# A change to a kernel

A Trainium2 kernel in Tile for eight cores. Each change is traced through the code before it is run; then its result is given, and at the end why.

## The inputs

From the reference program:

~~~python
D_MODEL = 1024
BATCH = 1
SEQ = 2048
DEPTH = 1
CHUNK = 64
CONV_CH = 512
CONV_HEADS = 8
CONV_WIDTH = 31
SSM_CH = 512
SSM_GROUP_CH = 16
SSM_GROUPS = SSM_CH // SSM_GROUP_CH
SSM_STATE = 64
D_MIX = CONV_CH + SSM_CH
D_IN = 2 * CONV_CH + SSM_CH
N_EXPERTS = 64
TOP_K = 8
N_ROUTE_GROUPS = 8
TOPK_ROUTE_GROUPS = 4
D_EXPERT = 256
ROUTED_SCALE = 2.5
MOE_BLOCK = 128
NORM_EPS = 1e-6
kernel_name = 'hymba_conformer_s5_moe_block'
_drawn_inputs = setup_float32
def setup_float32(seed: int = 0) -> dict:
    key = jax.random.key(0)
    ks = iter(jax.random.split(key, 40))
    f32 = jnp.float32
    def nrm(shape, scale):
        return jax.random.normal(next(ks), shape, f32) * scale
    def gain(shape):
        return 1.0 + nrm(shape, 0.05)
    L = DEPTH
    G, P, H = SSM_GROUPS, SSM_STATE, SSM_GROUP_CH
    inp = {}
    inp['x'] = nrm((BATCH, SEQ, D_MODEL), 1.0)
    inp['c'] = nrm((BATCH, D_MODEL), 1.0)
    inp['w_ada'] = nrm((L, D_MODEL, 6 * D_MODEL), D_MODEL ** -0.5)
    inp['b_ada'] = nrm((L, 6 * D_MODEL), 0.02)
    inp['g_pre_mix'] = gain((L, D_MODEL))
    inp['g_post_mix'] = gain((L, D_MODEL))
    inp['w_in'] = nrm((L, D_MODEL, D_IN), D_MODEL ** -0.5)
    inp['conv_w'] = nrm((L, CONV_WIDTH, 1, CONV_CH), CONV_WIDTH ** -0.5)
    inp['conv_b'] = nrm((L, CONV_CH), 0.02)
    inp['conv_ln_g'] = gain((L, CONV_CH))
    inp['conv_ln_b'] = nrm((L, CONV_CH), 0.02)
    inp['ssm_a_re'] = -0.5 + nrm((L, G, P), 0.01)
    inp['ssm_a_im'] = jnp.broadcast_to(jnp.pi * jnp.arange(P, dtype=f32), (L, G, P)) + nrm((L, G, P), 0.01)
    inp['ssm_log_dt'] = jax.random.uniform(next(ks), (L, G), f32, minval=math.log(0.001), maxval=math.log(0.1))
    inp['ssm_b_re'] = nrm((L, G, P, H), (2 * H) ** -0.5)
    inp['ssm_b_im'] = nrm((L, G, P, H), (2 * H) ** -0.5)
    inp['ssm_c_re'] = nrm((L, G, H, P), (2 * P) ** -0.5)
    inp['ssm_c_im'] = nrm((L, G, H, P), (2 * P) ** -0.5)
    inp['ssm_d'] = nrm((L, SSM_CH), 1.0)
    inp['ssm_w_glu'] = nrm((L, SSM_CH, SSM_CH), SSM_CH ** -0.5)
    inp['ssm_b_glu'] = nrm((L, SSM_CH), 0.02)
    inp['g_out_conv'] = gain((L, CONV_CH))
    inp['g_out_ssm'] = gain((L, SSM_CH))
    inp['w_out'] = nrm((L, D_MIX, D_MODEL), D_MIX ** -0.5)
    inp['g_pre_ffn'] = gain((L, D_MODEL))
    inp['g_post_ffn'] = gain((L, D_MODEL))
    inp['w_router'] = nrm((L, D_MODEL, N_EXPERTS), D_MODEL ** -0.5)
    inp['b_router'] = nrm((L, N_EXPERTS), 0.01)
    inp['we_gate'] = nrm((L, N_EXPERTS, D_MODEL, D_EXPERT), D_MODEL ** -0.5)
    inp['we_up'] = nrm((L, N_EXPERTS, D_MODEL, D_EXPERT), D_MODEL ** -0.5)
    inp['we_down'] = nrm((L, N_EXPERTS, D_EXPERT, D_MODEL), D_EXPERT ** -0.5)
    inp['ws_gate'] = nrm((L, D_MODEL, D_EXPERT), D_MODEL ** -0.5)
    inp['ws_up'] = nrm((L, D_MODEL, D_EXPERT), D_MODEL ** -0.5)
    inp['ws_down'] = nrm((L, D_EXPERT, D_MODEL), D_EXPERT ** -0.5)
    return inp
def setup_float32(seed=0):
    import zlib
    import numpy as np
    out = dict(_drawn_inputs(seed))
    spreads = {}
    factors = {'ssm_a_re': 5.791, 'ssm_b_glu': 2.85}
    for name, (base, spread) in spreads.items():
        noise = np.random.default_rng([zlib.crc32(name.encode()), seed]).standard_normal(out[name].shape)
        drawn = base * np.exp(spread * noise) if base else spread * noise
        out[name] = __import__('jax').numpy.asarray(drawn.astype(out[name].dtype))
    for name, factor in factors.items():
        out[name] = (out[name] * factor).astype(out[name].dtype)
    return out
def setup_inputs():
    return {k: jnp.asarray(v).astype(jnp.bfloat16) for k, v in setup_float32(0).items()}
~~~

## The kernel

This version passes the check below. Parts that the changes do not touch are left out, as marked.

~~~python
import math
import numpy as np
from concourse import bass, mybir
from concourse.libnrt import PhysicalAddress, get_dma_mask_from_physical, logical_to_physical_core_id
F32 = mybir.dt.float32
F16 = mybir.dt.float16
BF = mybir.dt.bfloat16
I32 = mybir.dt.int32
ACT = mybir.ActivationFunctionType
ALU = mybir.AluOpType
AX = mybir.AxisListType
ALL8 = [list(range(8))]
CORES = ("core_a", "core_b", "hbm")
EPS = 1e-6
def input_shard_spec():
    return {
        "w_ada": (None, None, CORES),
        "b_ada": (None, CORES),
        "ssm_a_re": (None, CORES, None),
        "ssm_a_im": (None, CORES, None),
        "ssm_log_dt": (None, CORES),
        "ssm_b_re": (None, CORES, None, None),
# ... lines 23 to 27 left out
class Mem:
    def __init__(self, pool, cap):
        self.pool, self.cap, self.used, self.slots, self.ph, self.n = pool, cap, [], {}, (0, 0), 0
        self.top = 0
    def place(self, size, ph):
        late = 94 * 1024
        lows = (0, late, 158 * 1024) if ph[1] < 0.5 else (158 * 1024, 142 * 1024, 126 * 1024, late, 0) if ph[1] < 1 else (late, 0) if ph[1] < 2 or ph[0] > 4 else (0,)
        off = next((s for s in (self.fit(size, ph, low) for low in lows) if s + size <= self.cap), None)
        assert off is not None, ("sbuf full", size, ph)
        self.used.append((off, size, ph))
        self.top = max(self.top, off + size)
        return off
    def fit(self, size, ph, off):
        for o, z, p in sorted(u for u in self.used if u[2][0] <= ph[1] and ph[0] <= u[2][1]):
            if o - off >= size:
                break
            off = max(off, o + z)
        return off
    def reserve(self, name, size, off, ph):
        self.slots[name] = ([off], size, [0])
        self.used.append((off, size, ph))
    def hold(self, name, size, ph, bufs=1):
        self.slots[name] = ([self.place(size, ph) for _ in range(bufs)], size, [0])
    def tile(self, shape, dt, name, ph=None, tag=None, bufs=1):
        size = int(np.prod(shape[1:])) * (4 if dt in (F32, I32) else 2)
        size = -(-size // 32) * 32
        ph = ph or self.ph
        key = tag or name
        if key not in self.slots:
            self.slots[key] = ([self.place(size, ph) for _ in range(bufs)], size, [0])
        offs, sz, cnt = self.slots[key]
        assert size <= sz, key
        off = offs[cnt[0] % len(offs)]
        cnt[0] += 1
        self.n += 1
        return self.pool.tile(shape, dt, name="%s_%d" % (name, self.n), offset=off)
class View:
    def __init__(self, mem):
        self.mem, self.ph = mem, (0, 2)
    def tile(self, shape, dt, name, ph=None, tag=None, bufs=1):
        return self.mem.tile(shape, dt, name, ph or self.ph, tag, bufs)
def make_consts(nc, pool):
    c = {}
    ones = pool.tile([128, 128], F32, name="ones_f")
    nc.vector.memset(ones[:], 1.0)
    ident = pool.tile([128, 128], F32, name="ident_f")
    nc.gpsimd.affine_select(out=ident[:], in_=ones[:], pattern=[[-1, 128]], compare_op=ALU.is_equal,
                            fill=0.0, base=0, channel_multiplier=1)
    ident16 = pool.tile([128, 128], F16, name="ident16")
    identb = pool.tile([128, 128], BF, name="identb")
    nc.vector.tensor_copy(identb[:], ident[:])
    nc.vector.tensor_copy(ident16[:], ident[:])
    ones16 = pool.tile([128, 128], F16, name="ones16")
    nc.vector.memset(ones16[:], 1.0)
    mean16 = pool.tile([128, 128], F16, name="mean16")
    nc.vector.memset(mean16[:], 1.0 / 512)
    sel8 = pool.tile([8, 8, 128], F16, name="sel8", ph=(0, 2))
# ... lines 85 to 88 left out
    c["rank_d"] = nc.inline_tensor(np.tile(np.arange(8, dtype=np.float32)[:, None, None], (1, 128, 1)), name="rank_col")
# ... lines 90 to 92 left out
def kernel(tc, ins, outs):
    nc = tc.nc
    pid = nc.partition_id()
    V, S, G, T = nc.vector, nc.scalar, nc.gpsimd, nc.tensor
    with tc.sbuf_pool(name="sb", bufs=1) as sb, \
            tc.psum_pool(name="ps", bufs=1) as ps, \
            tc.tile_pool(name="dr", bufs=1, space=bass.MemoryType.DRAM) as dr:
# ... lines 100 to 103 left out
        for name, size, ph, bufs in [("wo", 16384, (0.5, 2), 1), ("oo", 8192, (2, 2), 1), ("x2", 8192, (2, 5), 1), ("h2", 4096, (2, 3.1), 1),
                                     ("wg", 4096, (0.5, 1), 1), ("wgp", 4096, (1, 1), 1), ("mhl", 3072, (1, 2), 1), ("Gf", 2048, (1, 5), 1),
                                     ("Gm", 2048, (1, 2), 1), ("A2", 2048, (1, 2), 1), ("B2", 2048, (1, 2), 1), ("gb", 2048, (0.5, 2), 3),
                                     ("gB", 2048, (1, 2), 1), ("a", 2048, (1, 2), 1), ("x", 4096, (0, 2), 1), ("junk", 2048, (0, 2), 1)]:
            keep.hold(name, size, ph, bufs)
        C = make_consts(nc, keep)
        x2 = keep.tile([128, 2, 1024], F32, name="x2", ph=(2, 5))
        h2 = keep.tile([128, 2, 1024], F16, name="h2", ph=(2, 3.1))
        C["yacc"] = dr.tile([2176, 1024], BF, name="yacc")
        mixer(tc, nc, pid, ins, C, keep, ps, dr, x2, h2)
        moe(tc, nc, pid, ins, outs, C, keep, ps, dr, x2, h2)
def rsq(nc, out, ss, n, tmp, first=None):
    V = nc.vector
    t, u = tmp[:, 0], tmp[:, 1]
    (first or V).tensor_scalar(t, ss, 1.0 / n, EPS, op0=ALU.mult, op1=ALU.add)
    V.tensor_scalar(u.bitcast(I32), t.bitcast(I32), 1, None, op0=ALU.arith_shift_right)
    V.tensor_scalar(t, t, 0.5, None, op0=ALU.mult)
    V.tensor_scalar(out.bitcast(I32), u.bitcast(I32), -1.0, 1597463007.0, op0=ALU.mult, op1=ALU.add)
    for _ in range(2):
        V.tensor_tensor(u, out, out, op=ALU.mult)
        V.tensor_tensor(u, u, t, op=ALU.mult)
        V.scalar_tensor_tensor(out, u, 1.5, out, op0=ALU.subtract, op1=ALU.mult)
class After:
    def __init__(self, tc, eng, first):
        self.tc, self.eng, self.first = tc, eng, first
    def __getattr__(self, name):
        f = getattr(self.eng, name)
        def call(*args, **kw):
            r = f(*args, **kw)
            self.tc.add_manual_dep(r.ins, self.first.ins.name,
                                   mybir.DependencyInfo(mybir.DependencyClass.NoSync, mybir.DependencyReason.DATA), reason="order")
            return r
        return call
def mm(ps, name="mm"):
    return ps.tile([128, 512], F32, name=name, tag="mm", bufs=6)
def mm16(ps):
    return ps.tile([128, 1024], F16, name="mmh", tag="mm", bufs=6)
def load_perm(nc, t, src):
    for r in range(8):
        nc.sync.dma_start(t[16 * r:16 * r + 16, :], src[64 * r:64 * r + 64].rearrange("(g h) -> h g", h=16),
                            allow_slow_non_contiguous=True)
def mixer(tc, nc, pid, ins, C, keep, ps, dr, x2, h2):
    V, S, G, T = nc.vector, nc.scalar, nc.gpsimd, nc.tensor
    P = View(keep)
    P.ph = (0, 2)
    TWO_PI = 6.2831850
    MAGIC = 12582912.0
    id16, idb = C["ident16"], C["identb"]
    D = nc.sync.dma_start
    cc = P.tile([128, 8], BF, name="cc", ph=(0, 0.8))
    D(cc[:], ins["c"][0, :].rearrange("(k p) -> p k", p=128), allow_slow_non_contiguous=True)
    cw = P.tile([31, 512], BF, name="cw", ph=(0, 0.8))
    D(cw[:], ins["conv_w"][0, :, 0, :])
    x = P.tile([128, 2, 1024], BF, name="x")
    nc.scalar.dma_start(x[:], ins["x"][0, bass.ds(pid * 256, 256), :].rearrange("(p i) d -> p i d", i=2))
    xh = P.tile([32, 1024], BF, name="xh", ph=(0, 0.3))
    hs = nc.snap((pid * 256 + 2016) % 2048)
    nc.scalar.dma_start(xh[:], ins["x"][0, bass.ds(hs, 32), :])
    wada = P.tile([128, 8, 768], BF, name="wada", ph=(0, 0.3))
    for k in range(4):
        D(wada[:, 2 * k:2 * k + 2, :], ins["w_ada"][0, 256 * k:256 * k + 256, :].rearrange("(k p) n -> p k n", p=128))
    bada = P.tile([1, 768], BF, name="bada", ph=(0, 0.3))
    D(bada[:], ins["b_ada"][0:1, :])
    raw1 = P.tile([128, 4, 16], BF, name="raw1", ph=(0, 0.9))
    raw2 = P.tile([128, 4, 16], BF, name="raw2", ph=(0, 0.9))
# ... lines 169 to 173 left out
    cin1 = P.tile([64, 128], BF, name="cin1", ph=(0, 0.9))
    cin2 = P.tile([64, 128], BF, name="cin2", ph=(0, 0.9))
# ... lines 176 to 180 left out
    g1 = P.tile([8, 128], BF, name="g1", ph=(0, 0.8))
    D(g1[:], ins["g_pre_mix"][0, :].rearrange("(k p) -> k p", p=128))
    wins = P.tile([128, 8, 512], BF, name="wins", ph=(0, 0.8))
    wing = P.tile([128, 8, 1024], BF, name="wing", ph=(0, 0.8))
    for k in range(2):
        D(wins[:, 4 * k:4 * k + 4, :], ins["w_in"][0, 512 * k:512 * k + 512, 1024:1536].rearrange("(k p) n -> p k n", p=128))
    dsk = P.tile([16, 4], BF, name="dsk", ph=(0, 1))
    D(dsk[:], ins["ssm_d"][0, :].rearrange("(g h) -> h g", h=16), allow_slow_non_contiguous=True)
    vec = P.tile([16, 128], BF, name="vec", ph=(0, 0.8))
    for i, nm in enumerate(["conv_b", "conv_ln_g", "conv_ln_b", "g_out_conv"]):
        D(vec[4 * i:4 * i + 4, :], ins[nm][0, :].rearrange("(k p) -> k p", p=128))
    vmask = P.tile([128, 1], F32, name="vmask", ph=(0, 0.8))
    C["rank"] = keep.tile([128, 1], F32, name="rank", ph=(0, 4))
    D(C["rank"][:], C["rank_d"][bass.ds(pid, 1), :, :].rearrange("a p o -> (a p) o"))
    D(vmask[:], C["mask_d"][bass.ds(pid, 1), :, :].rearrange("a p o -> (a p) o"))
    identE = P.tile([128, 128, 32], BF, name="identE", ph=(0, 1))
    ie = G.tensor_copy(identE[:], idb[:].unsqueeze(2).to_broadcast([128, 128, 32]))
    GE = After(tc, G, ie)
    pA = P.tile([8, 128], BF, name="pA", ph=(0, 1))
    for hf in range(2):
        GE.dma_start(pA[0:4, 64 * hf:64 * hf + 64], ins["ssm_a_re"][0])
        GE.dma_start(pA[4:8, 64 * hf:64 * hf + 64], ins["ssm_a_im"][0])
    ldt = P.tile([4, 1], BF, name="ldt", ph=(0, 1))
    GE.dma_start(ldt[:], ins["ssm_log_dt"][0, :].unsqueeze(1))
    ptb = ps.tile([128, 1024], BF, name="ptb", tag="trb", bufs=2)
    for j in range(4):
        tl_ = T.transpose(ptb[:, 32 + 32 * j:63 + 32 * j], cw[:, 128 * j:128 * j + 128], idb[0:31, 0:31])
    wc = P.tile([128, 4, 32], BF, name="wc", ph=(0, 1))
    V.memset(wc[:], 0.0)
    V.tensor_scalar(wc[:, :, 0:31], ptb[:, 32:160].rearrange("p (j k) -> p j k", k=32)[:, :, 0:31], 0.5, None, op0=ALU.mult)
    def diag(j, eng):
        dg = P.tile([128, 128, 32], BF, name="dg", ph=(0, 1), tag="dg", bufs=2)
        return dg, eng.tensor_tensor(dg[:], identE[:], wc[:, j, :].unsqueeze(1).to_broadcast([128, 128, 32]), op=ALU.mult)
    zt = P.tile([128, 1024], BF, name="zt", ph=(0, 0.9))
    G.memset(zt[:], 0.0)
    kk = P.tile([128, 18], F32, name="kk", ph=(0, 1))
    G.iota(kk[:, 0:9], pattern=[[1, 9]], base=0, channel_multiplier=0, allow_small_or_imprecise_dtypes=True)
    G.iota(kk[:, 9:18], pattern=[[-1, 9]], base=8, channel_multiplier=0, allow_small_or_imprecise_dtypes=True)
    sc = P.tile([128, 8], F32, name="silu_c", ph=(0, 0.8))
    S.activation(sc[:], cc[:], ACT.Silu)
    sc16 = P.tile([128, 8], F16, name="silu_c16", ph=(0, 0.8))
    V.tensor_copy(sc16[:], sc[:])
    mrow = P.tile([1, 768], F32, name="mrow", ph=(0, 0.3))
    pta, ptc = mm(ps), mm(ps)
    TA = After(tc, T, tl_)
# ... lines 226 to 230 left out
    mall = keep.tile([8, 768], F32, name="mall", ph=(0, 1))
# ... lines 232 to 234 left out
    junk = P.tile([128, 1024], F16, name="junk")
    ss = P.tile([128, 4], F32, name="ss", ph=(0, 0.8))
    V.memset(ss[:], 1.0)
    S.activation(junk[:], x[:, 0, :], ACT.Square, accum_out=ss[:, 0:1])
    junk2 = P.tile([128, 1024], F16, name="junk2", ph=(0, 0.3))
    j2 = After(tc, V, C["last"]).scalar_tensor_tensor(junk2[:], x[:, 1, :], 1.0, x[:, 1, :], op0=ALU.mult, op1=ALU.mult, accum_out=ss[:, 1:2])
    S.activation(junk[0:32, :], xh[:], ACT.Square, accum_out=ss[0:32, 2:3])
    rs = P.tile([128, 4], F32, name="rs", ph=(0, 0.8))
    tmp4 = P.tile([128, 2, 4], F32, name="tmp4", ph=(0, 0.8))
    rsq(nc, rs[:], ss[:], 1024, tmp4[:], After(tc, V, j2))
    xn = P.tile([128, 2, 1024], F16, name="xn", ph=(0, 0.8))
    xhn = P.tile([32, 1024], F16, name="xhn", ph=(0, 0.8))
# ... lines 247 to 258 left out
    VD, TD = After(tc, V, dgs[0][1]), After(tc, T, xl_)
    ldtw = P.tile([4, 128], BF, name="ldtw", ph=(0, 1))
    VD.tensor_copy(ldtw[:], ldt[:].to_broadcast([4, 128]))
    ptb = ps.tile([128, 1024], BF, name="ptb", tag="trb", bufs=2)
    TD.transpose(ptb[:, 0:8], pA[:], idb[0:8, 0:8])
    TD.transpose(ptb[:, 8:12], ldtw[:], idb[0:4, 0:4])
    par = P.tile([128, 12], F32, name="par", ph=(0, 1))
    V.tensor_copy(par[:], ptb[:, 0:12])
    ar, ai = par[:, 0:4], par[:, 4:8]
    dt = P.tile([128, 4], F32, name="dt", ph=(0, 1))
    S.activation(dt[:], par[:, 8:12], ACT.Exp)
    adt = P.tile([128, 4], F32, name="adt", ph=(0, 1))
    V.tensor_tensor(adt[:], ar, dt[:], op=ALU.mult)
    wss = P.tile([128, 8, 4, 128], BF, name="wss", ph=(0, 0.8))
# ... lines 273 to 281 left out
    ptb = ps.tile([128, 1024], BF, name="ptb", tag="trb", bufs=2)
    T.transpose(ptb[:, 0:8], g1[:], idb[0:8, 0:8])
    T.transpose(ptb[:, 8:24], vec[:], idb[0:16, 0:16])
    g1c = P.tile([128, 8], F32, name="g1c", ph=(0, 0.8))
    V.tensor_copy(g1c[:], ptb[:, 0:8])
    vecs = keep.tile([128, 16], F32, name="vecs", ph=(0, 2))
    V.tensor_copy(vecs[:], ptb[:, 8:24])
    sgn = P.tile([128, 1], F32, name="sgn", ph=(0, 1))
    V.memset(sgn[0:64], -1.0)
    V.memset(sgn[64:128], 1.0)
    nsgn = P.tile([128, 1], F32, name="nsgn", ph=(0, 1))
    V.tensor_scalar(nsgn[:], sgn[:], -1.0, None, op0=ALU.mult)
    kkb = kk[:].unsqueeze(1).to_broadcast([128, 4, 18])
    E = P.tile([128, 4, 18], F32, name="E", ph=(0, 1))
    V.tensor_tensor(E[:], kkb, adt[:].unsqueeze(2).to_broadcast([128, 4, 18]), op=ALU.mult)
    S.activation(E[:], E[:], ACT.Exp)
    f1 = P.tile([128, 4], F32, name="f1", ph=(0, 1))
    V.scalar_tensor_tensor(f1[:], ai, 1.0 / (2 * math.pi), dt[:], op0=ALU.mult, op1=ALU.mult)
    ph = P.tile([128, 2, 4, 18], F32, name="ph", ph=(0, 0.9))
    phr = P.tile([128, 2, 4, 18], F32, name="phr", ph=(0, 0.9))
# ... lines 302 to 306 left out
    mcol = keep.tile([128, 48], F32, name="mcol", ph=(0, 1))
    pt = ps.tile([128, 512], F32, name="pmc", tag="mm", bufs=6)
# ... lines 309 to 311 left out
    A1 = P.tile([128, 8], F32, name="A1", ph=(0, 0.8))
# ... lines 313 to 317 left out
    VH = After(tc, V, pk)
    hT = P.tile([128, 8, 288], F16, name="hT", ph=(0, 0.8))
# ... lines 320 to 328 left out
    VL = After(tc, V, hl)
    SL = After(tc, S, ha)
    Li = P.tile([128, 4, 18], F32, name="Li", ph=(0, 0.9))
    Lr = P.tile([128, 4, 18], F32, name="Lr", ph=(0, 0.9))
    VL.tensor_tensor(Li[:], E[:], ph[:, 0], op=ALU.mult)
    VL.tensor_tensor(Lr[:], E[:], ph[:, 1], op=ALU.mult)
    den = P.tile([128, 4], F32, name="den", ph=(0, 1))
    t0 = P.tile([128, 4], F32, name="t0", ph=(0, 1))
    nr = P.tile([128, 4], F32, name="nr", ph=(0, 1))
    kr = P.tile([128, 4], F32, name="kr", ph=(0, 1))
    ki = P.tile([128, 4], F32, name="ki", ph=(0, 1))
# ... lines 340 to 353 left out
    r2 = P.tile([128, 4, 16], F32, name="r2b", ph=(0, 0.9))
    VL.tensor_scalar(r2[:], raw2[:], sgn[:, 0:1], None, op0=ALU.mult)
    Bs1 = P.tile([128, 4, 16], F32, name="Bs1", ph=(0, 0.9))
    Bs2 = P.tile([128, 4, 16], F32, name="Bs2", ph=(0, 0.9))
    tb = P.tile([128, 4, 16], F32, name="tb", ph=(0, 0.9))
# ... lines 359 to 366 left out
    def cross(eng, out, pa, A, pb, B, op, nm):
        sh = [128, 4, 8, 16]
        u1 = P.tile(sh, F32, name="u1", ph=(0, 0.9), tag="u1" + nm)
        u2 = P.tile(sh, F32, name="u2", ph=(0, 0.9), tag="u2" + nm)
        for g in range(4):
            eng.tensor_tensor(u1[:, g], pa[:, g].unsqueeze(2).to_broadcast(sh[0:1] + sh[2:]), A[:, g].unsqueeze(1).to_broadcast(sh[0:1] + sh[2:]), op=ALU.mult)
            eng.tensor_tensor(u2[:, g], pb[:, g].unsqueeze(2).to_broadcast(sh[0:1] + sh[2:]), B[:, g].unsqueeze(1).to_broadcast(sh[0:1] + sh[2:]), op=ALU.mult)
        return eng.tensor_tensor(out, u1[:], u2[:], op=op)
    Vp = P.tile([128, 4, 15, 16], F16, name="Vp", ph=(0, 0.9))
    V.memset(Vp[:], 0.0)
    V2 = P.tile([128, 4, 8, 16], F16, name="V2", ph=(0, 0.9))
# ... lines 378 to 382 left out
    zs = P.tile([128, 4, 256], F16, name="zs", ph=(0.5, 1))
# ... lines 384 to 388 left out
    zall = P.tile([16, 8, 4, 256], F16, name="zall", ph=(0.5, 0.9))
# ... lines 390 to 392 left out
    wg = P.tile([128, 4, 512], BF, name="wg", ph=(0.5, 2))
    wo = P.tile([128, 8, 1024], BF, name="wo", ph=(0.5, 2))
# ... lines 395 to 397 left out
    bg = P.tile([128, 4], BF, name="bg", ph=(0.5, 2))
    gs_ = P.tile([128, 4], BF, name="gs", ph=(0.5, 2))
# ... lines 400 to 404 left out
    for gname in ("g_post_mix", "g_pre_ffn", "g_post_ffn"):
        gb = P.tile([128, 1024], BF, name="gb", ph=(0.5, 2), tag="gb", bufs=3)
# ... lines 407 to 418 left out
    def conv_in(j, T, S):
        pg = mm(ps)
        for k in range(8):
            T.matmul(pg[:, 0:288], wing[:, k, 512 + 128 * j:640 + 128 * j], hT[:, k, :], start=k == 0, stop=k == 7)
        th = P.tile([128, 288], F16, name="th", ph=(0.5, 0.8), bufs=4)
        ta = S.activation(th[:], pg[:, 0:288], ACT.Tanh, scale=0.5)
        pv = mm(ps)
        for k in range(8):
            C["vin"] = T.matmul(pv[:, 0:288], wing[:, k, 128 * j:128 * j + 128], hT[:, k, :], start=k == 0, stop=k == 7)
        V.scalar_tensor_tensor(v[:, j, :], th[:], 1.0, pv[:, 0:288], op0=ALU.add, op1=ALU.mult)
        V.tensor_scalar(v[:, j, 0:32], v[:, j, 0:32], vmask[:, 0:1], None, op0=ALU.mult)
        return ta
    v = P.tile([128, 4, 288], F16, name="v", ph=(0.5, 1))
    ta = conv_in(0, After(tc, T, zl), After(tc, S, zc))
    pidle = mm(ps)
    TI = After(tc, T, C["vin"])
    for _ in range(8):
        TI.matmul(pidle[:], idb[:], wing[:, 0, 0:512], start=True, stop=True)
    ST = After(tc, S, ta)
    ptb = ps.tile([128, 1024], BF, name="ptb", tag="trb", bufs=2)
    T.transpose(ptb[:, 0:64], cin1[:], idb[0:64, 0:64])
    T.transpose(ptb[:, 64:128], cin2[:], idb[0:64, 0:64])
    Cs1 = P.tile([128, 4, 16], F32, name="Cs1", ph=(0, 0.9))
    V.tensor_scalar(Cs1[:], ptb[:, 0:64].rearrange("p (g h) -> p g h", g=4), nsgn[:, 0:1], None, op0=ALU.mult)
    Cs2 = P.tile([128, 4, 16], F32, name="Cs2", ph=(0, 0.9))
    V.tensor_scalar(Cs2[:], ptb[:, 64:128].rearrange("p (g h) -> p g h", g=4), -1.0, None, op0=ALU.mult)
    C16 = P.tile([128, 4, 16], F16, name="C16", ph=(0, 0.9))
    V.tensor_copy(C16[:], Cs1[:])
    R1 = P.tile([128, 4, 8, 16], F16, name="R1", ph=(0.5, 1))
    R2 = P.tile([128, 4, 8, 16], F16, name="R2", ph=(0.5, 1))
    ur_, ui_ = Lr[:, :, 1:9], Li[:, :, 1:9]
    GP = After(tc, G, poke)
    GD = GP
    cross(GD, R1[:], ur_, Cs1, ui_, Cs2, ALU.add, "r")
    r2l = cross(GD, R2[:], ur_, Cs2, ui_, Cs1, ALU.subtract, "r")
    ic = P.tile([128, 256], F32, name="ic", ph=(0, 0.9))
    G.iota(ic[:], pattern=[[1, 256]], base=0, channel_multiplier=0, allow_small_or_imprecise_dtypes=True)
    f8 = P.tile([128, 4], F32, name="f8", ph=(0, 1))
    f8r = P.tile([128, 4], F32, name="f8r", ph=(0, 1))
# ... lines 458 to 461 left out
    for nm, off in (("sin", 0.0), ("cos", 0.25)):
        t = P.tile([128, 4, 256], F32, name="tab_" + nm, ph=(0, 1))
        tr = P.tile([128, 4, 256], F32, name="tabr", ph=(0.5, 0.6))
# ... lines 465 to 477 left out
    Q = P.tile([16, 240], F16, name="Q", ph=(0, 1))
    V.memset(Q[:], 0.0)
    V.tensor_copy(Q[:, 112:128], id16[0:16, 0:16])
    Q8 = P.tile([16, 8, 16], BF, name="Q8", ph=(0, 1))
    V.tensor_copy(Q8[:], idb[0:16, 0:16].unsqueeze(1).to_broadcast([16, 8, 16]))
    pd = mm(ps)
    T.matmul(pd[:, 0:4], Q8[:].rearrange("p a b -> p (a b)"), dsk[:], start=True, stop=True)
    dvec = P.tile([128, 4], F32, name="dvec", ph=(0, 1))
    V.tensor_copy(dvec[:], pd[:, 0:4])
    W1 = P.tile([128, 4, 128], F16, name="W1", ph=(0.5, 1))
    W2 = P.tile([128, 4, 128], F16, name="W2", ph=(0.5, 1))
    pw = ps.tile([128, 1024], F16, name="ptr", tag="trb", bufs=2)
# ... lines 490 to 494 left out
    Tp = P.tile([128, 4, 128], F16, name="Tp", ph=(0.5, 1))
    ptp = mm(ps)
    for g in range(4):
        vf = Vp[:, g].rearrange("p a b -> p (a b)")
        for t in range(8):
            T.matmul(ptp[:, 128 * g + 16 * t:128 * g + 16 * t + 16], vf[:, (7 - t) * 16:(7 - t) * 16 + 128], C16[:, g, :],
                     start=True, stop=True)
    for g in range(4):
        V.scalar_tensor_tensor(Tp[:, g, :], C["ident"][:], dvec[:, g:g + 1], ptp[:, 128 * g:128 * g + 128], op0=ALU.mult, op1=ALU.add)
    zv = zall[:].rearrange("h r g (c t) -> h t g r c", t=8)
    U = P.tile([128, 4, 256], F16, name="U", ph=(0.5, 1))
# ... lines 506 to 511 left out
    X1 = P.tile([128, 4, 256], F16, name="X1", ph=(1, 1))
    X2 = P.tile([128, 4, 256], F16, name="X2", ph=(1, 1))
    V.memset(X1[:, :, 0:1], 0.0)
    V.memset(X2[:, :, 0:1], 0.0)
    for gp in range(2):
        gs = slice(2 * gp, 2 * gp + 2)
        p1, p2 = mm(ps), mm(ps)
        for g in (2 * gp, 2 * gp + 1):
            o = 256 * (g % 2)
            T.matmul(p1[:, o:o + 256], W1[:, g, :], U[:, g, :], start=True, stop=True)
            pl2 = T.matmul(p2[:, o:o + 256], W2[:, g, :], U[:, g, :], start=True, stop=True)
        ra = P.tile([128, 2, 256], F32, name="ra", ph=(1, 1), tag="ra")
        rb = P.tile([128, 2, 256], F32, name="rb", ph=(1, 1), tag="rb")
# ... lines 525 to 533 left out
    wdn = P.tile([128, 8, 2, 1024], BF, name="wdn", ph=(1, 4))
    C["wdn"] = wdn
    def fetch_down(js, mark):
        G.tensor_copy(wdn[0:1, js[0]:js[-1] + 1, 0, 0:1], mark)
        for j in js:
            nc.sync.dma_start(wdn[:, j, :, :], ins["we_down"][0, bass.ds(pid + 8 * j, 1), :, :].rearrange("a (k p) n -> p (a k) n", p=128))
    fetch_down(range(4), v[0:1, 3, 284:288].unsqueeze(2))
    yc = P.tile([128, 4, 256], F16, name="yc", ph=(1, 1))
    def conv(j, dg, T):
        pt = mm(ps)
        for k in range(31):
            cl = T.matmul(pt[:, 0:256], dg[:, :, k], v[:, j, 2 + k:258 + k], start=k == 0, stop=k == 30)
        V.tensor_scalar(yc[:, j, :], pt[:, 0:256], vecs[:, j:j + 1], None, op0=ALU.add)
        return cl
    VX = After(tc, V, xl)
    cl = conv(0, dgs[0][0], After(tc, T, pl2))
    SR, TR = After(tc, S, ta), After(tc, T, cl)
    mhl = P.tile([8, 2, 768], F16, name="mhl", ph=(1, 2))
# ... lines 552 to 554 left out
    for nm, base, gname, add1 in [("Gm", 2048, "g_post_mix", 0.0), ("A2", 4096, "g_pre_ffn", 1.0), ("B2", 3072, None, 0.0),
                                  ("Gf", 5120, "g_post_ffn", 0.0)]:
        t = keep.tile([128, 1024], F16, name=nm, ph=(1, 5 if nm == "Gf" else 2))
# ... lines 558 to 560 left out
        for hf in range(2):
# ... lines 562 to 571 left out
            if gname:
                rt = P.tile([128, 512], F16, name="rt", ph=(1, 1), bufs=4)
# ... lines 574 to 578 left out
    gT = P.tile([64, 8, 256], F16, name="gT", ph=(1, 1))
    for k in range(2):
        py = mm(ps)
        ks = slice(128 * k, 128 * k + 128)
        for g in range(4):
            o = py[:, 128 * g:128 * g + 128]
            T.matmul(o, U[:, g, ks], Tp[:, g, :], start=True, stop=False)
            T.matmul(o, X1[:, g, ks], R1[:, g].rearrange("p a b -> p (a b)"), start=False, stop=False)
            rl2 = T.matmul(o, X2[:, g, ks], R2[:, g].rearrange("p a b -> p (a b)"), start=False, stop=True)
        Y = P.tile([128, 8, 4, 16], F16, name="Y", ph=(1, 1), tag="Y", bufs=2)
        S.activation(Y[:].rearrange("c t g h -> c g t h"), py[:].rearrange("c (g t h) -> c g t h", g=4, t=8), ACT.Gelu_apprx_tanh)
        pg = ps.tile([128, 1024], F16, name="ptr", tag="trb", bufs=2)
        for t in range(8):
            T.transpose(pg[0:64, 128 * t:128 * t + 128], Y[:, t].rearrange("c g h -> c (g h)"), id16[:])
        for hf in range(2):
# ... lines 594 to 599 left out
    gB = P.tile([128, 4, 256], F16, name="gB", ph=(1, 2))
# ... lines 601 to 603 left out
    wgp = P.tile([128, 4, 4, 128], BF, name="wgp", ph=(1, 2))
# ... lines 605 to 607 left out
    b = P.tile([128, 4, 256], F16, name="b", ph=(1, 2))
    bgh = P.tile([128, 4], F32, name="bgh", ph=(1, 2))
    V.tensor_scalar(bgh[:], bg[:], 0.5, None, op0=ALU.mult)
    gsf = P.tile([128, 4], F32, name="gsf", ph=(1, 2))
    V.tensor_scalar(gsf[:], gs_[:], 0.5, None, op0=ALU.mult)
    bsq = P.tile([128, 4, 256], F16, name="bsq", ph=(1, 1))
    oo = P.tile([128, 2, 1024], F32, name="oo", ph=(2, 2))
    tq = P.tile([128, 2, 4], F32, name="tq", ph=(1, 2))
    rab = P.tile([128, 4], F32, name="rab", ph=(1, 2))
# ... lines 617 to 619 left out
    dd = P.tile([128, 4, 256], F32, name="dd", ph=(1, 1))
    for j in range(4):
        V.tensor_tensor(dd[:, j, :], yc[:, j, :], pm[:, 0:256], op=ALU.subtract)
    sq = P.tile([128, 4, 256], F16, name="sq", ph=(1, 1))
# ... lines 624 to 630 left out
    for j in range(4):
# ... lines 632 to 634 left out
        sg = P.tile([128, 256], F32, name="sg", ph=(1, 1), tag="sg", bufs=4)
        S.activation(sg[:], pt[:, 0:256], ACT.Tanh, scale=0.5, bias=bgh[:, j:j + 1])
        sgs.append(sg)
    pidle = mm(ps)
    def idle(n, first):
        for _ in range(n):
            r = After(tc, T, first).matmul(pidle[:], idb[:], wo[:, 0, 0:512], start=True, stop=True)
        return r
    TD = After(tc, T, idle(4, glu))
    rl = P.tile([128, 2], F32, name="rl", ph=(1, 1))
    tmpl = P.tile([128, 2, 2], F32, name="tmpl", ph=(1, 1))
    rsq(nc, rl[:], pvv[:, 0:2], 512, tmpl[:])
    prl = mm(ps)
    dgl = P.tile([128, 2, 128], F32, name="dgl", ph=(1, 1))
    for i in range(2):
        dl = V.tensor_scalar(dgl[:, i, :], C["ident"][:], rl[:, i:i + 1], None, op0=ALU.mult)
        pr = TD.matmul(prl[:, 128 * i:128 * i + 128], C["ones"][:], dgl[:, i, :], start=True, stop=True)
    TD = After(tc, T, idle(5, pr))
    VD = After(tc, V, dl)
    for j in range(4):
        VD.scalar_tensor_tensor(b[:, j, :], sgs[j][:], 1.0, gB[:, j, :], op0=ALU.add, op1=ALU.mult)
    a = P.tile([128, 4, 256], F16, name="a", ph=(1, 2))
    asq = P.tile([128, 4, 256], F16, name="asq", ph=(1, 1))
# ... lines 658 to 660 left out
    epsc = P.tile([128, 1], F32, name="epsc2", ph=(1, 2))
    V.memset(epsc[:], EPS)
    warm = P.tile([128, 1], F32, name="warm1", ph=(2, 2))
    SQ = After(tc, S, sl_)
    SQ.activation(warm[:], epsc[:], ACT.Sqrt)
    VD = After(tc, V, dm)
    bs = P.tile([128, 4, 256], F16, name="bs", ph=(1, 2))
    for j in range(4):
        bl = VD.tensor_scalar(bs[:, j, :], b[:, j, :], gsf[:, j:j + 1], None, op0=ALU.mult)
    VD = After(tc, V, bl)
# ... lines 671 to 676 left out
    def sums(t):
        pss = ps.tile([128, 8], F32, name="pss", tag="mm", bufs=6)
        for i in range(2):
            for j in range(4):
                T.matmul(pss[:, i:i + 1], split(t, j, i), C["ones16"][:, 0:1], start=j == 0, stop=j == 3)
        return pss
    def part(t, i, hf, w0, TT):
        po = mm(ps)
        for j in range(4):
            TT.matmul(po[:], split(t, j, i), wo[:, w0 + j, 512 * hf:512 * hf + 512], start=j == 0, stop=j == 3)
        return po
# ... lines 688 to 694 left out
    def fetch_gate_up(js, mark):
        G.tensor_copy(wgu[0:1, js[0]:js[-1] + 1, 0, 0:1], mark)
        G.tensor_copy(wgu[0:1, js[0]:js[-1] + 1, 0, 256:257], mark)
        for j in js:
            for q, nm in enumerate(("we_gate", "we_up")):
                nc.sync.dma_start(wgu[:, j, :, 256 * q:256 * q + 256], ins[nm][0, bass.ds(pid + 8 * j, 1), :, :].rearrange("a (k p) n -> p (a k) n", p=128))
    C["fetch"] = fetch_gate_up
    wgu = P.tile([128, 8, 8, 512], BF, name="wgu", ph=(2, 4))
    C["wgu"] = wgu
    mark = gB[0:1, 3, 254:255]
    wsg = P.tile([128, 8, 512], BF, name="wsg", ph=(2, 3.1))
    wr = P.tile([128, 8, 64], BF, name="wr", ph=(2, 3.1))
    br = P.tile([128, 64], BF, name="br", ph=(2, 3.1))
# ... lines 708 to 717 left out
    st = P.tile([128, 8], F32, name="st", ph=(2, 2))
    ro = P.tile([128, 8], F32, name="ro", ph=(2, 2))
    def norm(c):
        V.tensor_tensor(st[:, c:c + 1], st[:, c:c + 1], st[:, c + 1:c + 2], op=ALU.add)
        r = SQ.activation(st[:, c + 1:c + 2], st[:, c:c + 1], ACT.Sqrt, scale=1.0 / 1024, bias=epsc[:])
        V.reciprocal(ro[:, c:c + 1], st[:, c + 1:c + 2])
        return ro[:, c:c + 1], r
# ... lines 725 to 730 left out
        for hf, sl in halves:
# ... lines 732 to 738 left out
        for hf, sl in halves:
# ... lines 740 to 747 left out
        for hf, sl in halves:
            V.scalar_tensor_tensor(h2[:, i, sl], oo[:, i, sl], rn2[i], rows["B2"][:, sl], op0=ALU.mult, op1=ALU.add)
    warm = P.tile([128, 1], F32, name="warm2", ph=(2, 2))
    After(tc, S, last).activation(warm[:], epsc[:], ACT.Sigmoid)
NB = 80
OWN = 16
SPILL = 5
EARLY = 4
PIECES = {4: (0, 1), **{b: (b - 3,) for b in range(5, 19)}}
def moe_consts(nc, C, P, G):
    V = nc.vector
    iv = P.tile([128, 16], I32, name="iv", ph=(3, 3.9))
    tokT = P.tile([128, 16], F16, name="tokT", ph=(3, 3.9))
    G.iota(iv[:].rearrange("p (r i) -> p r i", i=2), pattern=[[256, 8], [1, 2]], base=1, channel_multiplier=2)
    G.tensor_copy(tokT[:], iv[:])
    io128 = P.tile([128, 128], F16, name="io128", ph=(3, 3.9))
    G.iota(io128[:], pattern=[[1, 128]], base=0, channel_multiplier=0, allow_small_or_imprecise_dtypes=True)
    ltab = P.tile([128, 128, 2], F16, name="ltab", ph=(3, 3.9))
    G.tensor_scalar(ltab[:], io128[:].unsqueeze(2).to_broadcast([128, 128, 2]), 1.0, None, op0=ALU.add)
    btab = P.tile([128, 16, 128], F16, name="btab", ph=(3, 3.9))
    G.tensor_copy(btab[:], io128[:, 0:16].unsqueeze(2).to_broadcast([128, 16, 128]))
    tri = P.tile([128, 128], F16, name="tri", ph=(3, 3.9))
    G.affine_select(out=tri[:], in_=C["ones16"][:], pattern=[[1, 128]], compare_op=ALU.is_gt, fill=0.0, base=0, channel_multiplier=-1)
    G.tensor_scalar(tri[:], tri[:], 1.0, None, op0=ALU.subtract)
    d0 = P.tile([128, 8, 16], F32, name="d0", ph=(3, 3.9))
    V.memset(d0[:], 1.0)
    V.memset(d0[:, :, 0:1], 0.0)
    one8 = P.tile([128, 8], F32, name="one8", ph=(3, 4))
    V.memset(one8[:], 1.0)
    jm = P.tile([128, 8], F32, name="jm", ph=(3, 3.9))
# ... lines 778 to 780 left out
    pidx = P.tile([128, 1], I32, name="pidx", ph=(3, 3.9))
    G.iota(pidx[:], pattern=[[0, 1]], base=0, channel_multiplier=1)
    io72 = P.tile([128, NB], F32, name="io72", ph=(3, 3.9))
    G.iota(io72[:], pattern=[[1, NB]], base=0, channel_multiplier=0, allow_small_or_imprecise_dtypes=True)
    lidx = P.tile([128, 1], F32, name="lidx", ph=(3, 4))
    G.iota(lidx[:], pattern=[[0, 1]], base=2048, channel_multiplier=1, allow_small_or_imprecise_dtypes=True)
    lane0 = P.tile([128, 1], F32, name="lane0", ph=(3, 4))
    G.iota(lane0[:], pattern=[[0, 1]], base=0, channel_multiplier=1, allow_small_or_imprecise_dtypes=True)
    return tokT, io128, ltab, btab, tri, d0, one8, jm, pidx, io72, lidx, lane0
def moe(tc, nc, pid, ins, outs, C, keep, ps, dr, x2, h2):
    V, S, G, T = nc.vector, nc.scalar, nc.gpsimd, nc.tensor
    P = View(keep)
    P.ph = (3, 4)
    id16, idf, idb = C["ident16"], C["ident"], C["identb"]
    yacc, wgu, wdn = C["yacc"], C["wgu"], C["wdn"]
    wsg, wr, br = C["wsg"], C["wr"], C["br"]
    hall = dr.tile([2048, 1024], F16, name="hall")
    gall = P.tile([8, 8, 2, 128], F16, name="gall", ph=(2, 3.9))
# ... lines 799 to 804 left out
    h2T = P.tile([128, 8, 256], F16, name="h2T", ph=(3, 3.1))
    for k in range(8):
        pq = ps.tile([128, 1024], F16, name="ptr", tag="trb", bufs=2)
# ... lines 808 to 815 left out
    score = P.tile([128, 2, 64], F32, name="score", ph=(3, 3.1))
    sg = S.activation(score[:].rearrange("p i e -> p (i e)"), pl[:, 0:128], ACT.Sigmoid)
    SK = After(tc, S, sg)
    mTs = P.tile([128, 2, 256], F16, name="mTs", ph=(3, 5))
    shared = []
    for f in range(2):
# ... lines 822 to 826 left out
        sils = P.tile([128, 256], F32, name="sils%d" % f, ph=(3, 3.2))
        SK.activation(sils[:], pgs[:, 0:256], ACT.Silu)
        shared.append((sils, pus))
    bia = P.tile([128, 2, 64], F32, name="bia", ph=(3, 3.1))
    V.tensor_tensor(bia[:], score[:], br[:].unsqueeze(1).to_broadcast([128, 2, 64]), op=ALU.add)
    mx = P.tile([128, 16, 8], F32, name="mx", ph=(3, 3.1))
# ... lines 833 to 835 left out
    gsc = P.tile([128, 16], F32, name="gsc", ph=(3, 3.1))
    V.tensor_tensor(gsc[:], mx[:, :, 0], mx[:, :, 1], op=ALU.add)
    gmx = P.tile([128, 16], F32, name="gmx", ph=(3, 3.1))
    gneg = P.tile([128, 16], F32, name="gneg", ph=(3, 3.1))
# ... lines 840 to 844 left out
    top = P.tile([128, 2, 8], F32, name="top", ph=(3, 3.1))
    rep = P.tile([128, 2, 64], F32, name="rep", ph=(3, 3.1))
# ... lines 847 to 850 left out
    ssum = P.tile([128, 4], F32, name="ssum", ph=(3, 3.1))
# ... lines 852 to 855 left out
    gate = P.tile([128, 2, 8, 8], F16, name="gate", ph=(3, 3.1))
    gT64 = P.tile([64, 2, 128], F16, name="gT64", ph=(3, 3.1))
    pg = ps.tile([128, 1024], F16, name="ptr", tag="trb", bufs=2)
# ... lines 859 to 868 left out
    for f, (sils, pus) in enumerate(shared):
        V.tensor_tensor(mTs[:, f, :], sils[:], pus[:, 0:256], op=ALU.mult)
    C["fetch"](range(3, 8), gall[0:1, 0, 0, 0:5].unsqueeze(2))
    V.tensor_scalar(pidx[:], pidx[:], 15, None, op0=ALU.bitwise_and)
    bidx = P.tile([128, 1], F32, name="bidx", ph=(3, 3.9))
    V.tensor_copy(bidx[:], pidx[:])
    pt = ps.tile([128, 1024], F16, name="ptr", tag="trb", bufs=2)
    for t in range(16):
        T.transpose(pt[:, 8 * t:8 * t + 8], gall[:, t // 2, t % 2, :], id16[0:8, 0:8])
    M = P.tile([128, 8, 16], F16, name="M", ph=(3, 3.9))
    V.tensor_scalar(M[:], pt[:, 0:128].rearrange("p (t j) -> p j t", j=8), 0.0, None, op0=ALU.is_gt)
    gt = P.tile([128, 8, 16], F16, name="gt", ph=(3, 3.9))
    V.tensor_copy(gt[:], pt[:, 0:128].rearrange("p (t j) -> p j t", j=8))
    pp = mm(ps)
    Mf = M[:].rearrange("p j t -> p (j t)")
    T.matmul(pp[:, 128:256], C["ones16"][:], Mf, start=True, stop=True)
    T.matmul(pp[:, 0:128], tri[:], Mf, start=True, stop=True)
    fj = lambda t: t[:].rearrange("p j t -> p (j t)")
    inc = P.tile([128, 8, 16], F32, name="inc", ph=(3, 3.9))
    V.tensor_tensor_scan(fj(inc), fj(d0), pp[:, 128:256], 0.0, op0=ALU.mult, op1=ALU.add)
    posi = P.tile([128, 8, 16], I32, name="posi", ph=(3, 3.9))
    V.tensor_tensor(fj(posi), fj(inc), pp[:, 0:128], op=ALU.add)
    li = P.tile([128, 8, 16], I32, name="li_", ph=(3, 3.9))
    V.tensor_scalar(li[:], posi[:], 127, None, op0=ALU.bitwise_and)
    lf = P.tile([128, 8, 16], F16, name="lf", ph=(3, 3.9))
    V.scalar_tensor_tensor(lf[:], li[:], 1.0, M[:], op0=ALU.add, op1=ALU.mult)
    nlf = P.tile([128, 16], F32, name="nlf", ph=(3, 3.9))
    V.tensor_scalar(nlf[:], lf[:, 6, :], -1.0, 1.0, op0=ALU.mult, op1=ALU.add)
    V.tensor_scalar(posi[:], posi[:], 7, None, op0=ALU.arith_shift_right)
    bfl = P.tile([128, 8, 16], F16, name="bfl", ph=(3, 3.9))
    V.tensor_copy(bfl[:], posi[:])
    B = P.tile([128, 3, 16, 128], F16, name="B", ph=(3.2, 3.9))
    sh = [128, 16, 128]
    tokB = P.tile([128, 8, 16], F16, name="tokB", ph=(3, 3.9))
# ... lines 903 to 906 left out
    VB = After(tc, V, b2)
# ... lines 908 to 911 left out
    As = {j: P.tile(sh4, F16, name="Ag%d" % j, ph=(3.2, 3.9)) for j in (6, 7)}
# ... lines 913 to 918 left out
    for j in (0, 1, 2, 3, 6, 4, 7, 5):
        if j in As:
            A = As[j]
        else:
            A = P.tile(sh4, F16, name="A", ph=(3.2, 3.9), bufs=3)
# ... lines 924 to 926 left out
    tab = P.tile([128, 2, 8, 16], F16, name="tabm", ph=(3.2, 3.9))
    V.tensor_copy(tab[:].rearrange("p v j b -> p j v b"), ptab[:, 0:256].rearrange("p (j v b) -> p j v b", j=8, v=2))
    cnt = inc[:, :, 15]
    nbi = P.tile([128, 8], I32, name="nbi", ph=(3, 3.9))
    V.tensor_scalar(nbi[:], cnt, 127.0, None, op0=ALU.add)
    V.tensor_scalar(nbi[:], nbi[:], 7, None, op0=ALU.arith_shift_right)
    nb = P.tile([128, 8], F32, name="nb", ph=(3, 3.9))
    V.tensor_copy(nb[:], nbi[:])
    binc = P.tile([128, 8], F32, name="binc", ph=(3, 3.9))
    V.tensor_tensor_scan(binc[:], one8[:], nb[:], 0.0, op0=ALU.mult, op1=ALU.add)
    bq = P.tile([128, 4], F32, name="bq", ph=(3, 3.9))
    jt = P.tile([128, 8], F32, name="jt", ph=(3, 3.9))
# ... lines 939 to 945 left out
    Sel = P.tile([128, NB], F16, name="Sel", ph=(3.2, 4))
    V.tensor_scalar(Sel[:], io72[:], bq[:, 2:3], None, op0=ALU.is_equal)
    tT = P.tile([128, 2, 128], F16, name="tT", ph=(3.2, 4))
    pt3 = ps.tile([128, 1024], F16, name="ptr", tag="trb", bufs=2)
# ... lines 950 to 953 left out
    for v in range(2):
        T.matmul(pf[:, OWN * v:OWN * v + OWN], tT[:, v, :], Sel[:, 0:OWN], start=True, stop=True)
    def slots(tok, gate, n, nm):
        ig = P.tile([128, n], I32, name="idg" + nm)
        V.tensor_scalar(ig[:], tok, 1.0, 0.0, op0=ALU.subtract, op1=ALU.max)
        gf = P.tile([128, n], F32, name="fl" + nm)
        S.copy(gf[:], gate)
        sf = P.tile([128, 2, n], F32, name="sf" + nm)
        si = P.tile([128, 2, n], I32, name="si" + nm)
# ... lines 963 to 966 left out
        isc = P.tile([128, n], I32, name="ids" + nm)
# ... lines 968 to 970 left out
    je = P.tile([1, OWN], F32, name="je", ph=(3.2, 3.9))
# ... lines 972 to 974 left out
    jei = P.tile([1, OWN], I32, name="jei")
    V.tensor_copy(jei[:], je[:])
    brow = P.tile([NB, 260], F16, name="brow")
    V.memset(brow[:, 256:260], 0.0)
    jr = P.tile([128, 1], F32, name="jr")
    jt7 = P.tile([128, 8], F32, name="jt7")
    V.scalar_tensor_tensor(jt7[:, 0:7], binc[:, 0:7], lane0[:, 0:1], one8[:, 0:7], op0=ALU.is_le, op1=ALU.mult, accum_out=jr[:])
    V.scalar_tensor_tensor(brow[:, 256:257], jr[0:NB], 8.0, C["rank"][0:NB], op0=ALU.mult, op1=ALU.add)
    ncol = P.tile([32, 1], F32, name="ncol")
# ... lines 984 to 987 left out
    def gather(idg_ap):
        xg = P.tile([128, 1024], F16, name="xg", bufs=5)
        G.indirect_dma_start(xg[:], None, hall[:], bass.IndirectOffsetOnAxis(idg_ap, 0))
        return xg
    def flip(xg):
        pq = ps.tile([128, 1024], F16, name="ptr", tag="trb", bufs=2)
        for k in range(8):
            T.transpose(pq[:, 128 * k:128 * k + 128], xg[:, 128 * k:128 * k + 128], id16[:])
        xT = P.tile([128, 1024], F16, name="xT", bufs=3)
        S.copy(xT[:, 0:512], pq[:, 0:512])
        V.tensor_copy(xT[:, 512:1024], pq[:, 512:1024])
        return xT
    def own(e):
        return (lambda k: wgf[:, bass.ds(e * 4096 + 512 * k, 512)],
                lambda f, hf: wdf[:, bass.ds(e * 2048 + (1024 * f + 512 * hf), 512)])
    def gate_up(xT, w, gate_ap):
        pgu = mm(ps)
        for k in range(8):
            T.matmul(pgu[:], xT[:, 128 * k:128 * k + 128], w[0](k), start=k == 0, stop=k == 7)
        sil = P.tile([128, 256], F32, name="sil", bufs=2)
        S.activation(sil[:], pgu[:, 0:256], ACT.Silu)
        m = P.tile([128, 256], F16, name="m_", bufs=3)
        V.scalar_tensor_tensor(m[:], sil[:], gate_ap, pgu[:, 256:512], op0=ALU.mult, op1=ALU.mult)
        return m
    def turn(m):
        pm = ps.tile([128, 1024], F16, name="ptr", tag="trb", bufs=2)
        for f in range(2):
            T.transpose(pm[:, 128 * f:128 * f + 128], m[:, 128 * f:128 * f + 128], id16[:])
        mT = P.tile([128, 256], F16, name="mT", bufs=3)
        V.tensor_copy(mT[:], pm[:, 0:256])
        return mT
    lastS = []
    def down(mT, w, ids_ap):
        ye = P.tile([128, 1024], BF, name="ye", bufs=3)
        for hf in range(2):
            po = mm(ps)
            for f in range(2):
                T.matmul(po[:], mT[:, 128 * f:128 * f + 128], w[1](f, hf), start=f == 0, stop=f == 1)
            ev = (S.copy, V.tensor_copy)[hf](ye[:, 512 * hf:512 * hf + 512], po[:])
            lastS.append(ev)
        return G.indirect_dma_start(yacc[:], bass.IndirectOffsetOnAxis(ids_ap, 0), ye[:], None, compute_op=ALU.add)
    tabD = dr.tile([8 * NB, 260], F16, name="tabD")
    nall = P.tile([32, 8], F32, name="nall")
    def share():
        pr = mm(ps)
        T.matmul(pr[0:NB, 0:256], Sel[:], tT[:].rearrange("p a b -> p (a b)"), start=True, stop=True)
        S.copy(brow[:, 0:256], pr[0:NB, 0:256])
        with tc.collective(replica_groups=ALL8, shared_outs=[tabD[:], nall[:]], sems=2) as col:
            col.remote_dma_broadcast_einops(tabD[:], brow[:], remote_sem=col.sems[0], repeat="R p f -> S (R p) f")
            col.remote_dma_broadcast_einops(nall[:].unsqueeze(2), ncol[:], remote_sem=col.sems[1], repeat="R p f -> S p R f")
            col.wait_inc(col.sems[0], 16, acquire=[tabD[:]])
            col.wait_inc(col.sems[1], 16, acquire=[nall[:]])
    def pick():
        sur = P.tile([32, 8], F32, name="sur")
        V.tensor_scalar(sur[:], nall[:], float(OWN), 0.0, op0=ALU.subtract, op1=ALU.max)
        cum = P.tile([32, 8], F32, name="cum")
        V.tensor_tensor_scan(cum[:], one8[0:32], sur[:], 0.0, op0=ALU.mult, op1=ALU.add)
        q = P.tile([32, 8], F32, name="q")
        g, r, lo, ok, row = (q[:, i:i + 1] for i in range(5))
        t8 = P.tile([32, 8], F32, name="t8")
# ... lines 1048 to 1054 left out
        rowi = P.tile([32, 1], I32, name="rowi")
        V.tensor_scalar(rowi[:], row, float(NB - 1), None, op0=ALU.add)
        kmi = P.tile([1, 1], I32, name="kmi")
        V.tensor_scalar(kmi[:], cum[0:1, 7:8], 7.0, None, op0=ALU.add)
        V.tensor_scalar(kmi[:], kmi[:], 3, None, op0=ALU.arith_shift_right)
        xr = P.tile([32, 260], F16, name="xr")
        G.indirect_dma_start(xr[:], None, tabD[:], bass.IndirectOffsetOnAxis(rowi[:, 0:1], 0))
        return xr, kmi
    def spread(xr):
        pq = ps.tile([128, 1024], F16, name="ptr", tag="trb", bufs=2)
        T.transpose(pq[:, 0:32], xr[:, 0:128], id16[0:32, 0:32])
        T.transpose(pq[:, 32:64], xr[:, 128:256], id16[0:32, 0:32])
        T.transpose(pq[0:1, 64:96], xr[:, 256:257], id16[0:32, 0:32])
        eF = P.tile([1, 32], I32, name="eF")
        V.tensor_copy(eF[:], pq[0:1, 64:96])
        return slots(pq[:, 0:32], pq[:, 32:64], 32, "_all") + (eF,)
    def borrow(e, late=False, n=None):
        ph, nm = ((4.5, 4.6), "_late") if late else ((4, 4.6), "")
        wgs = P.tile([128, 8, 512], BF, name="wgs" + nm, ph=ph, bufs=SPILL - EARLY if late else EARLY)
        wds = [P.tile([128, 1, 1024], BF, name="wds" + nm, ph=ph, bufs=2 * (SPILL - EARLY if late else EARLY)) for _ in range(2)]
        src = lambda nm: ins[nm][0, bass.ds(e, 1), :, :].rearrange("a (k p) n -> p (a k) n", p=128)
        pieces = [[(wgs[:, :, 0:256], src("we_gate"))], [(wgs[:, :, 256:512], src("we_up"))], [(wds[f][:], src("we_down")[:, f:f + 1]) for f in range(2)]]
        return (lambda k: wgs[:, k, :], lambda f, hf: wds[f][:, 0, 512 * hf:512 * hf + 512]), pieces
    BLOCKS = OWN + SPILL
    tabs = {}
    def cols(b):
        if b < OWN:
            return tuple(t[:, b:b + 1] for t in (idg, fl, ids))
        return tuple(t[:, b - OWN:b - OWN + 1] for t in tabs["all"][0:3])
    ws = {}
    def weights(b):
        if b not in ws:
            ws[b] = own(T.value_load(jei[0:1, b:b + 1], min_val=0, max_val=7))
        return ws[b]
    pidle = mm(ps)
    for _ in range(8):
        T.matmul(pidle[:], idb[:], wdn[:, 0, 0, 0:512], start=True, stop=True)
    xg = [gather(cols(b)[0]) for b in range(4)]
    xT = [flip(xg[0]), flip(xg[1])]
    ml = [gate_up(xT[0], weights(0), cols(0)[1])]
    for b in range(BLOCKS):
# ... lines 1096 to 1109 left out
        GP = After(tc, G, sc)
        for n in PIECES.get(b, ()):
            k = n // 3
            if k == SPILL:
                wsd = P.tile([128, 2, 1024], BF, name="wsd", ph=(4.5, 5))
                piece = [(wsd[:], ins["ws_down"][0].rearrange("(k p) n -> p k n", p=128))]
            else:
                if n % 3 == 0:
                    e = nc.sync.value_load(tabs["all"][3][0:1, k:k + 1], min_val=0, max_val=63)
                    ws[OWN + k], todo = borrow(e, k >= EARLY)
                piece = todo[n % 3]
            for dst, src in piece:
                GP.tensor_copy(dst[0:1, 0, 0:1], ml[b][0:1, 0:1])
                nc.sync.dma_start(dst, src)
    idF, flF, isF, eF = tabs["all"]
    (_, (kmax,)) = nc.values_load_multi_w_load_instructions(kmi[0:1, 0:1], min_val=0, max_val=32)
    with tc.For_i(SPILL, kmax) as b:
        cidg = P.tile([128, 1], I32, name="cidg")
        cids = P.tile([128, 1], I32, name="cids")
        cg = P.tile([128, 1], F32, name="cg")
# ... lines 1130 to 1137 left out
    ys = P.tile([128, 2, 2, 8, 512], BF, name="ys")
    fin = P.tile([128, 2, 2, 8, 512], BF, name="fin")
    xo = P.tile([128, 2, 1024], BF, name="xo")
    st = P.tile([128, 4], F32, name="st5")
    rr = P.tile([128, 4], F32, name="rr5")
    epsc = P.tile([128, 1], F32, name="epsc")
    V.memset(epsc[:], EPS)
    warm = P.tile([128, 1], F32, name="warm5")
    After(tc, S, lastS[-2]).activation(warm[:], epsc[:], ACT.Sqrt)
    ov = outs[0][0].rearrange("(r p i) (h d) -> p i h r d", p=128, i=2, h=2)
    pys = [mm(ps) for _ in range(4)]
    for i in range(2):
        for hf in range(2):
            for f in range(2):
                T.matmul(pys[2 * i + hf][:], mTs[:, f, 128 * i:128 * i + 128], wsd[:, f, 512 * hf:512 * hf + 512], start=f == 0, stop=False)
    pidle = mm(ps)
    for _ in range(8):
        T.matmul(pidle[:], idb[:], wsd[:, 0, 0:512], start=True, stop=True)
    with tc.collective(replica_groups=ALL8, shared_outs=[ys[:], fin[:]], sems=8) as col:
        for i in range(2):
            for hf in range(2):
                col.remote_dma_broadcast_einops(ys[:, i, hf], yacc[1024 * i:1024 * i + 1024, 512 * hf:512 * hf + 512], remote_sem=col.sems[2 * i + hf],
                                                rearrange="R (S p) f -> S p R f")
        V5, S5 = V, S
        for i in range(2):
            py = pys[2 * i:2 * i + 2]
            jk = P.tile([128, 512], F16, name="jk")
            yt = P.tile([128, 1024], F32, name="yt", bufs=2)
            for hf in range(2):
                col.wait_inc(col.sems[2 * i + hf], 16, acquire=[ys[:, i, hf]])
                for r in range(8):
                    T.matmul(py[hf][:], idb[:], ys[:, i, hf, r, :], start=False, stop=r == 7)
                S5.activation(jk[:], py[hf][:], ACT.Square, accum_out=st[:, 2 * i + hf:2 * i + hf + 1])
            for hf in range(2):
# ... lines 1172 to 1194 left out
~~~

## The check

Each version is built for the chip and then run in the instruction-level simulator with its race detector on. The run must end, and the outputs must be finite and agree with the reference within bounds. A version can fail by a data race, a semaphore race, a deadlock, NaN or inf, wrong values, a read of memory that it has not written, or a refusal by the build. The simulator fills memory that was never written with NaN and refuses most reads of bytes that still belong to an earlier tile. Tile gives a tile its slot at its first write; tiles of one tag take their slots in the order in which the code first writes them, while other ready work may be reordered; a deadlock over slots is found when the kernel is built.

## Change 1, to the kernel above

~~~diff
--- before.py
+++ after.py
@@ -1121,6 +1121,9 @@
             for dst, src in piece:
                 GP.tensor_copy(dst[0:1, 0, 0:1], ml[b][0:1, 0:1])
                 nc.sync.dma_start(dst, src)
+    pidle = mm(ps)
+    for _ in range(18):
+        T.matmul(pidle[:], idb[:], wsd[:, 0, 0:512], start=True, stop=True)
     idF, flF, isF, eF = tabs["all"]
     (_, (kmax,)) = nc.values_load_multi_w_load_instructions(kmi[0:1, 0:1], min_val=0, max_val=32)
     with tc.For_i(SPILL, kmax) as b:
@@ -1150,9 +1153,6 @@
         for hf in range(2):
             for f in range(2):
                 T.matmul(pys[2 * i + hf][:], mTs[:, f, 128 * i:128 * i + 128], wsd[:, f, 512 * hf:512 * hf + 512], start=f == 0, stop=False)
-    pidle = mm(ps)
-    for _ in range(8):
-        T.matmul(pidle[:], idb[:], wsd[:, 0, 0:512], start=True, stop=True)
     with tc.collective(replica_groups=ALL8, shared_outs=[ys[:], fin[:]], sems=8) as col:
         for i in range(2):
             for hf in range(2):
~~~

### Trace

1. Hunk one, after the `for b in range(BLOCKS)` loop and before `idF, flF, isF, eF = tabs["all"]`: a new `pidle = mm(ps)` (tag "mm", 6 bufs, one bank) and 18 matmuls reading `idb` and `wsd[:, 0, 0:512]`. Hunk two, after the `pys` matmuls and before the last collective: the earlier `pidle` and its 8 identical matmuls go. No semaphore or SBUF tile is named anew.

2. Does `wsd` exist as a name at the new place? `PIECES` is `4: (0, 1)` and `b: (b - 3,)` for b 5 to 18. First trip with work, b=4: n=0,1, k=0. Middle trip, b=11: n=8, k=2, the down piece. At b=17, n=14, k=4. At b=18, n=15, k=5, equal to `SPILL`, so `wsd = P.tile([128, 2, 1024], ...)` runs. `BLOCKS` is 16+5=21, so trips 19 and 20 follow, and the name is bound before the new lines.

3. Who writes the bytes that are read? At b=18 `piece` holds `(wsd[:], ins["ws_down"]...)`; `GP.tensor_copy(dst[0:1, 0, 0:1], ...)` marks one element and `nc.sync.dma_start(dst, src)` then fills all 128x2x1024. The matmul reads columns 0 to 511 of plane 0, inside the filled part. The DMA precedes the matmul in the code, so the dependency tracker puts a wait on its completion. No unwritten byte is read, though PE may wait here for the transfer.

4. Can that wait close a cycle? The DMA needs the mark. The mark needs `ml[18]` and is placed after `sc`, whose line is left out; both belong to the unrolled loop, traced before the idle matmuls. `wsd` has ph (4.5, 5), so its space may come from tiles ending at 4 such as `wgu` or `wdn`, read by blocks 0 to 15. Borrowed weights end at 4.6 and overlap its phase, so `fit` keeps them apart. Every printed predecessor is traced before the new matmuls, and none needs `pidle`.

5. PSUM slots: could `pidle` hold a bank that the dynamic loop needs? The tag has 6 slots and `pidle` takes one after the tiles of block 20. Nothing reads it, so its last accessor is matmul 18; then it is released. The loop body is partly left out, but its `mm` tiles come later in tag order and can take the slot once PE has passed matmul 18. That PE work awaits only step 3's DMA, not the loop.

6. After the loop, `pys = [mm(ps) for _ in range(4)]` takes four slots and holds each at least to the `S5.activation` that reads it. Previously a fifth tile followed; now none does at that place. Slot demand there falls from 5 to 4 of 6, so the tail cannot be short of a bank through this move.

7. Operand legality: `idb` is [128,128] BF, the moving operand 128x512 BF, the output [128,512] F32: 512x4 = 2048 bytes, one bank. The Trainium skill's PSUM page limits a matmul output to one such bank. Each of the 18 uses `start=True, stop=True`.

8. Could those starts clear another group's written-bits? The PSUM page says a first matmul clears the whole bank on the quadrants written. `pidle` has a bank of its own, since "mm" tiles are 2 KiB: six banks, and two for "trb" make eight. The `pys` groups open with `stop=False` after the loop and sit in other banks or in the released one; their own `start=f == 0` clears it afresh. Their sums therefore stay whole.

9. Races: the previous tile in `pidle`'s slot was read by S or V; slot release makes the first new write wait for those accessors. The 18 writes among themselves are on TensorE, whose matmuls complete in program order by the skill's tensor page. A later reader of that bank waits for its own later matmul.

10. Neighbours and removed waits: the removed block carried no reader and no wait that the collective uses. `col.remote_dma_broadcast_einops` sends `yacc`, and `col.wait_inc(..., 16, acquire=...)` guards `ys`; neither names `pidle`. The closing `T.matmul(py[hf][:], idb[:], ys...)` keeps its accumulation.

11. `wsd` must also survive across the dynamic loop, but the `pys` matmuls already read it after the loop and its phase runs to 5, so its lifetime is not extended.

12. Weighing: the riskiest access is the earlier read of `wsd` before the loop; `nc.sync.dma_start(dst, src)` at b=18 closes it. Output values do not depend on `pidle`. Left-out loop lines leave a small doubt about slots. The forecast is a pass.

Verdict before the run: it passes the check (chance of passing: 93 in 100).

### Result

The version passed the check.

## Why change 1 passed

A near version deadlocked:

~~~text
concourse.bass_interp.DeadlockException: Deadlock detected!
Tile mm_3184 (needed by I-3134, BassTileLoopBlock from kernel.py::1131) is waiting for a slot of tag 'mm' (without tag= or offset=, a tile's tag is its name) of pool 'ps' (bufs=6); only 4 of that tag's slots are held (by mm_3108, mm_3109, mm_3110, mm_3111), but this control-flow block can't start until as many are free as its body uses.
If the tiles on a line above must be live at the same time, raise bufs= for their tag or give some of them another tag.
Core 0, ins I-3222, InstActivation from kernel.py::132 deadlocked waiting for instruction I-3206, InstTensorCopy from kernel.py::1026 to start in instruction I-3222
[cut]
~~~

From that version to this one:

~~~diff
--- before.py
+++ after.py
@@ -1122,9 +1122,7 @@
                 GP.tensor_copy(dst[0:1, 0, 0:1], ml[b][0:1, 0:1])
                 nc.sync.dma_start(dst, src)
-    pys = [mm(ps) for _ in range(4)]
-    for i in range(2):
-        for hf in range(2):
-            for f in range(2):
-                T.matmul(pys[2 * i + hf][:], mTs[:, f, 128 * i:128 * i + 128], wsd[:, f, 512 * hf:512 * hf + 512], start=f == 0, stop=False)
+    pidle = mm(ps)
+    for _ in range(18):
+        T.matmul(pidle[:], idb[:], wsd[:, 0, 0:512], start=True, stop=True)
     idF, flF, isF, eF = tabs["all"]
     (_, (kmax,)) = nc.values_load_multi_w_load_instructions(kmi[0:1, 0:1], min_val=0, max_val=32)
@@ -1151,7 +1149,9 @@
     After(tc, S, lastS[-2]).activation(warm[:], epsc[:], ACT.Sqrt)
     ov = outs[0][0].rearrange("(r p i) (h d) -> p i h r d", p=128, i=2, h=2)
-    pidle = mm(ps)
-    for _ in range(6):
-        T.matmul(pidle[:], idb[:], wsd[:, 0, 0:512], start=True, stop=True)
+    pys = [mm(ps) for _ in range(4)]
+    for i in range(2):
+        for hf in range(2):
+            for f in range(2):
+                T.matmul(pys[2 * i + hf][:], mTs[:, f, 128 * i:128 * i + 128], wsd[:, f, 512 * hf:512 * hf + 512], start=f == 0, stop=False)
     with tc.collective(replica_groups=ALL8, shared_outs=[ys[:], fin[:]], sems=8) as col:
         for i in range(2):
~~~

The easiest place to break is the boundary of `with tc.For_i(SPILL, kmax) as b:`. The message states the rule: the control-flow block "can't start until as many are free as its body uses". It therefore needs its "mm" slots free together, not one by one.

In the near version, `pys = [mm(ps) for _ in range(4)]` and its matmuls stood before the loop. The final `ys` matmuls and `S5.activation(jk[:], py[hf][:], ...)` still use those tiles after it, so four of six slots stayed held. The message lists mm_3108 to mm_3111: four names in a row, as the list comprehension takes them, and `pys` are the only printed "mm" tiles written before that loop and used after it. Two were left, and the refusal shows that the body uses more; its lines are left out. The slots come free only after post-loop work, which needs the loop first.

Here, of `pidle` and `pys`, only `pidle` is written before the loop. Its last use is the eighteenth matmul, also before the loop, and nothing reads it, so its slot is released without help from later code. `pys` is written after the loop, where four of six slots suffice.

The new read of `wsd` is covered too: `PIECES` reaches n=15 at b=18, so k=5 equals `SPILL`, and `nc.sync.dma_start(dst, src)` fills the tile before the code reads it. Tile orders the matmuls after that DMA. The run settles the simulator's check only.

On a chip. No chip run of this version is shown, and a pass in the simulator leaves that open.

The trace in hindsight. The forecast was right; one slip is a word in step 5, which says that the matmuls await "only step 3's DMA". As step 9 says, the first of them also waits for the accessors of the slot's previous tile; those too come before the loop, so the conclusion stands. Step 5 decided it: `pidle` has no reader, and its release after the last of 18 matmuls needs nothing from the loop. That reason is sound but incomplete. The step spoke of the body's tiles taking the slot "later in tag order" and did not state that the block needs all its slots free at its start. Step 6 counted four of six slots after the loop correctly, without asking what four tiles held across the loop would do.

Steps 2 and 3 close the name and the bytes of `wsd`; the recount agrees. The doubt of step 12 about slots rested on left-out loop lines and is settled by the pass. Step 4's `sc` line is also left out; the pass shows no cycle through it.

To carry over. When a PSUM tile is written before a Tile dynamic loop, check whether its last use also comes before the loop; a tile used again afterwards keeps its slot, and, as the message puts it for the "mm" tiles here, the loop block can't start until as many slots of the tag are free as its body uses.
